# A change to a kernel

A Trainium2 kernel in Tile. Each change is traced through the code before it is run; then its result is given, and at the end why.

## The inputs

From the reference program:

~~~python
D_MODEL = 2048
BATCH = 1
SEQ = 256
DEPTH = 2
DEC_BATCH = 8
DEC_SEQ = 4
PAST_LEN = 2048
PAGE_SIZE = 128
N_MIXERS = 2
N_POOL_LAYERS = (DEPTH + 1) // 2
N_RET_LAYERS = DEPTH // 2
POOL_WINDOWS = (2, 4, 8, 16)
POOL_GROUPS = len(POOL_WINDOWS)
POOL_GW = D_MODEL // POOL_GROUPS
POOL_BUF = max(POOL_WINDOWS) - 1
RET_HEADS = 8
RET_DK = D_MODEL // RET_HEADS
RET_DV = 2 * RET_DK
RET_QK = RET_HEADS * RET_DK
RET_V = RET_HEADS * RET_DV
RET_CHUNK = 128
ROPE_BASE = 10000.0
FFN_DIM = 5632
CONV_W = 3
PLE_DIM = 256
EPS = 1e-6
kernel_name = "hybrid_pool_retention_decoder_step"
F32 = jnp.float32
_drawn_inputs = setup_inputs
def setup_inputs(seed: int = 0) -> dict:
    key = jax.random.key(seed)
    ks = jax.random.split(key, 24)
    nrm = jax.random.normal
    F2 = 2 * FFN_DIM
    return {
        "x_prompt": nrm(ks[0], (BATCH, SEQ, D_MODEL), F32),
        "x_sample": nrm(ks[1], (DEC_BATCH, DEC_SEQ, D_MODEL), F32),
        "p_prompt": nrm(ks[2], (DEPTH, BATCH, SEQ, PLE_DIM), F32),
        "p_sample": nrm(ks[3], (DEPTH, DEC_BATCH, DEC_SEQ, PLE_DIM), F32),
        "state_pool": nrm(ks[4], (N_POOL_LAYERS, DEC_BATCH, POOL_BUF, D_MODEL), F32),
        "state_ret": 0.1 * nrm(ks[5], (N_RET_LAYERS, DEC_BATCH, RET_HEADS, RET_DK, RET_DV), F32),
        "state_conv": nrm(ks[6], (DEPTH, DEC_BATCH, CONV_W - 1, F2), F32),
        "norm_mix": 1.0 + 0.02 * nrm(ks[7], (DEPTH, D_MODEL), F32),
        "norm_ffn": 1.0 + 0.02 * nrm(ks[8], (DEPTH, D_MODEL), F32),
        "norm_ple": 1.0 + 0.02 * nrm(ks[9], (DEPTH, D_MODEL), F32),
        "norm_final": 1.0 + 0.02 * nrm(ks[10], (D_MODEL,), F32),
        "pool_w": nrm(ks[11], (N_POOL_LAYERS, POOL_GROUPS, POOL_GW, POOL_GW), F32) * POOL_GW ** -0.5,
        "pool_scale": 0.5 + 0.05 * nrm(ks[12], (N_POOL_LAYERS, D_MODEL), F32),
        "ret_w_in": nrm(ks[13], (N_RET_LAYERS, D_MODEL, 2 * RET_QK + 2 * RET_V), F32) * D_MODEL ** -0.5,
        "ret_w_out": nrm(ks[14], (N_RET_LAYERS, RET_V, D_MODEL), F32) * RET_V ** -0.5,
        "ffn_w_up": nrm(ks[15], (DEPTH, D_MODEL, F2), F32) * D_MODEL ** -0.5,
        "ffn_conv_w": 0.5 * nrm(ks[16], (DEPTH, CONV_W, F2), F32),
        "ffn_conv_b": 0.01 * nrm(ks[17], (DEPTH, F2), F32),
        "ffn_w_down": nrm(ks[18], (DEPTH, FFN_DIM, D_MODEL), F32) * FFN_DIM ** -0.5,
        "ple_w_proj": nrm(ks[19], (DEPTH, PLE_DIM, D_MODEL), F32) * PLE_DIM ** -0.5,
        "ple_w_gate": nrm(ks[20], (DEPTH, D_MODEL, D_MODEL), F32) * D_MODEL ** -0.5,
    }
def setup_inputs(seed=0):
    import zlib
    import numpy as np
    out = dict(_drawn_inputs(seed))
    spreads = {}
    factors = {'norm_ple': 27.82, 'norm_final': 8.196, 'ffn_conv_b': 6.863}
    for name, (base, spread) in spreads.items():
        noise = np.random.default_rng([zlib.crc32(name.encode()), seed]).standard_normal(out[name].shape)
        drawn = base * np.exp(spread * noise) if base else spread * noise
        out[name] = __import__('jax').numpy.asarray(drawn.astype(out[name].dtype))
    for name, factor in factors.items():
        out[name] = (out[name] * factor).astype(out[name].dtype)
    return out
~~~

## The kernel

This version passes the check below. Parts that the changes do not touch are left out, as marked.

~~~python
from collections import deque
from contextlib import ExitStack
import numpy as np
import concourse.bass as bass
import concourse.tile as tile
from concourse import mybir
from concourse._compat import with_exitstack
F32 = mybir.dt.float32
F32R = mybir.dt.float32r
I32 = mybir.dt.int32
AF = mybir.ActivationFunctionType
ALU = mybir.AluOpType
MUL, ADD, SUB = ALU.mult, ALU.add, ALU.subtract
D = 2048
# ... lines 15 to 17 left out
NT = NP + NS
# ... lines 19 to 22 left out
DV = 512
# ... lines 24 to 28 left out
S_BUFS = 8
# ... lines 30 to 34 left out
PIECE = 1500.0
# ... lines 36 to 38 left out
def _constants():
# ... lines 40 to 44 left out
    for w, win in enumerate(WINDOWS):
# ... lines 46 to 50 left out
        for b in range(8):
            for t in range(4):
                n = 4 * b + t
                for j in range(t - win + 1, t + 1):
                    if j >= 0:
                        pc[4 * b + j, w, n] += 1 / win
                    elif w < 3:
# ... lines 58 to 97 left out
        self.pre, self.after, self.done = pre, after, done
# ... lines 99 to 101 left out
def trunk_kernel(ctx: ExitStack, tc: tile.TileContext, I: dict, O: dict):
    nc = tc.nc
    V, A, T, SP, GP = nc.vector, nc.scalar, nc.tensor, nc.sync, nc.gpsimd
# ... lines 105 to 108 left out
    free = deque(banks)
    kept = [0]
    def sbank():
        return free.popleft()
    def release(b):
        free.append(b)
# ... lines 115 to 117 left out
    x = cst.tile([128, KT, NT], F32, name="x")
    xh = cst.tile([128, KT, NT], F32R, name="xh")
    xl = cst.tile([128, KT, NT], F32R, name="xl")
    rb = cst.tile([128, NT], F32, name="rb")
    rtok = cst.tile([128, 3], F32, name="rtok")
    ssq = cst.tile([128, 3], F32, name="ssq")
    acc = cst.tile([128, NT], F32, name="acc")
# ... lines 125 to 130 stand in the diff
    class Op:
        __slots__ = ("eng", "cost", "fn", "nb", "key", "dep", "end", "late")
        def __init__(self, eng, cost, fn, nb=0, key=None, dep=(), late=0.0):
            self.eng, self.cost, self.fn, self.nb, self.key, self.dep, self.end = eng, cost, fn, nb, key, dep, 0.0
            self.late = late
    def charge(e, cost, at=0.0):
        t = clk[e] = max(clk[e], at) + cost
        return t
    def ov(n, fn, **kw):
        return Op("V", (n + 66) / 0.96, fn, **kw)
    def oa(n, fn, ptr=0, **kw):
        return Op("A", n / 1.2 + 93 * (1 + ptr), fn, **kw)
    def op_(cost, fn, **kw):
        return Op("P", cost, fn, **kw)
    def wait(n):
        return Op("W", n, None)
    def note(k):
        return Op("N", 0, lambda: ready.add(k))
    def chained(c):
        for a, b in zip(c, c[1:]):
            b.dep = (a,)
        return c
    def skew(chains):
# ... lines 154 to 156 left out
        for t in range(len(chains) + max(len(c) for c in chains) - 1):
            for i, c in enumerate(chains):
                if 0 <= t - i < len(c):
                    out.append(c[t - i])
        return out
    def fits(q):
        op = q[0]
        return op.nb <= len(free) - kept[0] and (op.key is None or op.key in ready)
    def inputs(op):
        return max((d.end for d in op.dep), default=0.0) + LAT + op.late
    def run(q):
        op = q.popleft()
        if op.eng in clk:
            op.end = charge(op.eng, op.cost, max(inputs(op), clk["P"] if op.eng != "P" else 0.0))
        if op.fn:
            op.fn()
    def timely(op):
        if op.eng == "N":
            return True
        if op.eng == "P":
            return inputs(op) <= clk["P"]
        return inputs(op) <= clk["P"] + SLACK and clk[op.eng] <= clk["P"] + SLACK
    def drain(q):
        if q and q[0].eng == "W":
            q[0].cost -= 1
            if q[0].cost > 0:
                return
            q.popleft()
        pe = 0
        while q and q[0].eng != "W" and fits(q) and timely(q[0]) and pe < 900:
            if q[0].eng == "P":
                pe += q[0].cost
            run(q)
# ... lines 190 to 200 stand in the diff
        while not cond():
            step()
    def force_key(k):
        force(lambda: k in ready)
    def flush():
        while main or side:
            step()
# ... lines 208 to 216 left out
    def rms_r():
        V.tensor_scalar(ssq, ssq, 1.0 / D, EPS, MUL, ADD)
# ... lines 219 to 225 left out
    def split_hl(hi, lo, src):
        A.copy(hi, src)
        V.tensor_tensor(lo, src, hi.bitcast(F32), SUB)
    def ssq_ops(M):
        if M == 0:
            return [oa(NT, lambda: A.activation(acc, x[:, M], AF.Square))]
# ... lines 232 to 235 left out
        return chained([oa(NT, square), ov(NT, lambda: V.tensor_tensor(acc, acc, sq[0], ADD))])
    def xg_ops(M, ph):
# ... lines 238 to 241 left out
        return chained([oa(NT, lambda: A.activation(xh[:, M], x[:, M], AF.Copy, scale=g), 1), ov(NT, low)])
    def norm_ops(ph, dep=()):
# ... lines 244 to 263 left out
        def keep():
            A.copy(rb, c[0][:, :NT])
            release(c[0])
            ready.add(("rb", ph))
        first = [op_(500, ssum, nb=1, dep=dep), Op("V", 2200, root)]
        if ph == PH_FINAL:
            return chained(first)
        return chained(first + [Op("V", 500, spread), op_(900, bcast, nb=1), oa(NT, keep)])
    lag = []
    def finalize(M, ph):
        a, b = ssq_ops(M), xg_ops(M, ph)
        main.extend([a[0], b[0]])
        main.extend(lag)
        lag[:] = [b[1]] + a[1:]
        if M == 15:
            main.extend(lag)
            last = tuple(lag)
            lag.clear()
            main.extend(norm_ops(ph, last))
# ... lines 283 to 293 left out
        st = ExitStack()
        phase_stack[0] = st
        return st.enter_context(tc.tile_pool(name=name, bufs=1))
    class PoolPhase:
        def loads(self):
            p = self.p = new_pool("poolp")
            t = lambda n, s: p.tile(s, F32, name=n)
            xp = I["x_prompt"][0]
            self.x0, self.x1, self.x4 = t("x0", [128, D]), t("x1", [128, D]), t("x4", [128, 512])
            self.sb, self.sbb = t("sb", [128, D]), t("sbb", [120, 512])
            self.pq, self.pc = t("pq", [128, 4, 272]), t("pc", [128, 6, 32])
            self.prow, self.gbc, self.sqs = t("prow", [128, 128]), t("gbc", [32, D]), t("sqs", [128, D // 2])
            self.sel, self.rsel = t("sel", [128, 2, 128]), t("rsel", [128, 2])
            self.xe, self.ge, self.g4 = t("xe", [120, 256]), t("ge", [120, 256]), t("g4", [128, 512])
            g0 = I["norm_mix"][0]
            x4 = I["x_sample"].rearrange("b t (c f) -> c (b t) f", c=4)
            for i, t in enumerate((self.x0, self.x1)):
                for h in range(2):
                    c = slice(h * (D // 2), (h + 1) * (D // 2))
                    if i == h == 1:
                        for j in range(4):
                            SP.dma_start(self.x4[32 * j:32 * j + 32], x4[j])
                        SP.dma_start(self.pc, I["pc"])
                    SP.dma_start(t[:, c], xp[128 * i:128 * i + 128, c])
                    if i == h == 0:
                        SP.dma_start(ident, I["ident"])
            for a, r in (("norm_mix", 0), ("norm_ffn", 32), ("norm_ple", 64)):
                GP.dma_start(self.prow[r:r + 32], I[a].rearrange("l (k c) -> (l k) c", c=128))
            GP.dma_start(self.prow[96:112], I["norm_final"].rearrange("(k c) -> k c", c=128))
            GP.dma_start(self.prow[112:128], I["pool_scale"].rearrange("l (k c) -> (l k) c", c=128))
            SP.dma_start(self.pq[:, 0], I["pq"][:, 0])
            SP.dma_start(self.sb[0:32], I["x_sample"].rearrange("b t d -> (b t) d"))
            SP.dma_start(self.gbc, g0.partition_broadcast(32))
            SP.dma_start(self.sb[32:88, 0:512], I["state_pool"][0, :, 8:15, 0:512])
            SP.dma_start(self.pq[:, 1], I["pq"][:, 1])
            SP.dma_start(self.sb[32:88, 512:2048], I["state_pool"][0, :, 8:15, 512:2048])
            for i in range(2):
                dma(i)
            SP.dma_start(self.pq[:, 2:4], I["pq"][:, 2:4])
            SP.dma_start(self.sbb, I["state_pool"][0, :, :, 1536:2048])
            for i in range(2, RAW_BUFS):
                dma(i)
            SP.dma_start(self.sel, I["sel"])
            SP.dma_start(self.xe, xp[241:256].rearrange("t (e c) -> (t e) c", e=8))
            for t in range(15):
                SP.dma_start(self.ge[8 * t:8 * t + 8], g0.rearrange("(e c) -> e c", e=8))
            for j in range(4):
                SP.dma_start(self.g4[32 * j:32 * j + 32], g0[512 * j:512 * j + 512].partition_broadcast(32))
        def start(self):
            V.memset(ones, 1.0)
            V.memset(ssq, 1.0)
            for i in range(4):
                if i == 3:
                    A.activation(self.sqs[:, 0:512], self.x4, AF.Square, accum_out=tiny[:, 8:9])
                t = (self.x0, self.x1)[i // 2][:, (i % 2) * (D // 2):(i % 2 + 1) * (D // 2)]
                A.activation(self.sqs[:, 0:D // 2], t, AF.Square, accum_out=tiny[:, 9 + i:10 + i])
# ... lines 350 to 373 left out
            clk["P"] = clk["A"] = clk["V"] = 13500.0
# ... lines 375 to 382 left out
            ops = skew(chains + self.quad(1))
            for n, op in enumerate(ops):
# ... lines 385 to 391 left out
        def direct(self, ops):
            for n, op in enumerate(ops):
                q = deque([op])
                run(q)
                if op.eng == "P" and n >= 4:
# ... lines 397 to 408 left out
        def weigh(self, gi):
            w = self.pq[:, gi]
            self.rdy = [
                oa(144, lambda: A.activation(w[:, 0:144], w[:, 0:144], AF.Copy, scale=rtok[:, 0:1]), 1),
                ov(128, lambda: V.tensor_scalar(w[:, 144:272], w[:, 144:272], rtok[:, 1:2], None, MUL))]
            return list(self.rdy)
        def sbg(self, gi):
            c = slice(512 * gi, 512 * gi + 512)
            return [ov(512, lambda: V.tensor_tensor(self.sb[0:32, c], self.sb[0:32, c], self.gbc[0:32, c], MUL))]
        def quad(self, gi):
            chains = []
            for M in range(4 * gi, 4 * gi + 4):
# ... lines 421 to 442 left out
                chains.append([op_(700 if gi < 3 else 850, prod, nb=1), Op("A", 480, high), Op("V", 440, low)])
                chains[-1][0].dep = tuple(self.rdy)
            return chains
        def last(self):
# ... lines 447 to 457 left out
            def out():
# ... lines 459 to 461 left out
                GP.dma_start(O["pool_s"][0, :, 0:11, :], I["state_pool"][0, :, 4:15, :])
                ready.add("rows")
            main.extend(chained([op_(250, factors, nb=1), Op("V", 150, keep), Op("V", 900, rows)]) + [Op("N", 0, out)])
        def build(self):
            for gi in range(4):
# ... lines 467 to 480 left out
                groups.append(Group(
                    4, wparts(I["pool_w"][0, gi], 0, 0),
                    lambda k, gi=gi: xmov(4 * gi + k),
                    lambda k, gi=gi, need=need: need(4 * gi + k), evac, pre, None, done))
    class FfnPhase:
        def __init__(self, l, ph, nxt):
            self.l, self.ph, self.nxt = l, ph, nxt
        def start(self):
            force(lambda: not side and "rows" in ready)
# ... lines 490 to 500 left out
            for s in range(3):
                SP.dma_start(cst_[:, s], I["ffn_conv_w"][l, s].rearrange("(m c) -> m c", c=128))
            SP.dma_start(cst_[:, 3], I["ffn_conv_b"][l].rearrange("(m c) -> m c", c=128))
            src = I["state_conv"][l].rearrange("b s (j k c) -> (b s) j k c", k=8, c=128)
# ... lines 505 to 523 left out
            side.append(wait(24))
            side.extend(skew([[op_(350, conv_t, nb=1), oa(352, conv_c)]] + [
                [op_(450, lambda j0=j0, j1=j1: state_t(j0, j1), nb=1),
                 oa(512, lambda j0=j0, j1=j1: state_c(j0, j1))] for j0, j1 in ((0, 4), (4, 8), (8, 11))]))
            side.append(note(("conv", l)))
# ... lines 529 to 539 left out
        def up_done(self, q, up, n):
            U, cv, l = self.U, self.cv, self.l
            s0 = 4 * (n % 2)
            mt0 = 4 * q + (FT if up else 0)
# ... lines 544 to 546 left out
            main.append(oa(64, lambda: A.copy(
                uv[:, :, :, 0:2], self.sc[:, mt0:mt0 + 4].rearrange("p q (b t) -> p q b t", t=2))))
            def chain(i):
# ... lines 550 to 553 left out
                def c0():
                    c[0] = self.p.tile([128, 306], F32, tag="cu" if up else "cg", name="c", bufs=4)
                    if not up:
# ... lines 557 to 570 left out
                def lo():
                    V.tensor_tensor(self.hl[:, hs], hf[0], self.hh[:, hs].bitcast(F32), SUB)
                    ready.add(("h", l, 4 * q + i))
                ops = [oa(304, c0, 2), ov(304, lambda: c1(1)), ov(304, lambda: c1(0))]
                if not up:
                    return ops + [oa(304, gate)]
                return ops + [ov(360, prod), oa(NT, lambda: A.copy(self.hh[:, hs], hf[0])), ov(NT, lo)]
            main.extend(skew([chain(i) for i in range(4)]))
            main.append(oa(64, lambda: A.copy(
                self.uls[:, mt0:mt0 + 4].rearrange("p q (b t) -> p q b t", t=2), uv[:, :, :, 4:6])))
            main.append(oa(8, lambda: A.copy(
                self.ulp[:, :, mt0:mt0 + 4].rearrange("p t q -> p q t"), U[:, s0:s0 + 4, 256:258])))
            main.append(note(("u", l, n)))
            if up and q == 10:
                main.append(Op("N", 0, self.tail_state))
        def tail_state(self):
# ... lines 587 to 605 left out
            def pc():
                up = self.p.tile([88, 2, 128], F32, name="ulpt")
                A.copy(up, c["p"][:88, 0:256].rearrange("p (s c) -> p s c", s=2))
                release(c["p"])
                for s in range(2):
                    GP.dma_start(O["conv_p"][l, 0, s].rearrange("(m c) -> m c", c=128), up[:, s])
            side.append(wait(2))
            side.extend(skew([[op_(450, lambda j0=j0, j1=j1: st(j0, j1), nb=1),
                               oa(512, lambda j0=j0, j1=j1: sc(j0, j1))]
                              for j0, j1 in ((0, 4), (4, 8), (8, 11))] + [[op_(250, pt, nb=1), oa(256, pc)]]))
        def build(self):
            l = self.l
            wu, wd = I["ffn_w_up"][l], I["ffn_w_down"][l]
# ... lines 619 to 621 left out
            def up_quad(q, up):
# ... lines 623 to 625 left out
                groups.append(Group(
                    KT, wparts(wu, 0, 512 * q + (FFN if up else 0)), xmov, xneed(self.ph),
                    lambda m, ps: self.up_evac(m, ps, n), pre, None,
                    lambda: self.up_done(q, up, n)))
            quads = [range(max(0, 2 * c - 1), 2 * c + 1) for c in range(6)]
            def down(c):
                kt = range(4 * quads[c][0], 4 * quads[c][-1] + 4)
                for mq in range(4):
# ... lines 634 to 638 left out
                    groups.append(Group(
# ... lines 640 to 649 left out
    class PlePhase:
        def __init__(self, l, ph, nxt):
            self.l, self.ph, self.nxt = l, ph, nxt
        def start(self):
            force(lambda: not side and ("u", self.l, 21) in ready)
# ... lines 655 to 658 left out
            SP.dma_start(pt, I["p_prompt"][l, 0].rearrange("(k p) c -> p k c", p=128))
            SP.dma_start(pts, I["p_sample"][l].rearrange("b t c -> (b t) c"))
# ... lines 661 to 672 left out
            side.append(wait(18))
            side.extend(skew([[op_(300, lambda k=k: tr(k), nb=1),
                               oa(NT, lambda k=k: A.copy(self.ph_[:, k], c[k][:, :NT])),
                               ov(NT, lambda k=k: lo(k))] for k in range(2)]))
            side.append(note(("p", l)))
            if self.nxt == PH_FINAL:
                self.sq = p.tile([128, 4, NT], F32, name="sqf")
                self.yt = p.tile([128, 2, D], F32, name="yt")
                self.ys = p.tile([32, D], F32, name="ys")
        def build(self):
            l, nxt = self.l, self.nxt
            wg, we = I["ple_w_gate"][l], I["ple_w_proj"][l]
            def fin_ops(M):
# ... lines 686 to 702 left out
                return chained([oa(NT, scale, 1), op_(330, tr, nb=1), oa(450, keep)])
            def finish():
# ... lines 705 to 709 left out
                for m in range(4):
                    M = 12 + m
                    fx.append(self.p.tile([128, NT], F32, tag="fx", name="fx", bufs=4))
# ... lines 713 to 720 left out
                for m in range(4):
                    ps = sbank()
                    tp.append(ps)
# ... lines 724 to 732 left out
            def fin_out():
                yp = O["y_p"][0]
                for k in range(2):
                    for h in range(2):
# ... lines 737 to 741 left out
                        SP.dma_start(yp[128 * k:128 * k + 128, c], self.yt[:, k, c])
                V.tensor_scalar(self.ys, self.ys, rtok[:32, 2:3], None, MUL)
                SP.dma_start(O["y_s"].rearrange("b t d -> (b t) d"), self.ys)
            for mq in range(4):
# ... lines 746 to 752 left out
                def eev(m, ps, mq=mq):
# ... lines 754 to 761 left out
                    main.append(ov(NT, lambda: V.tensor_tensor(x[:, M], x[:, M], sg[:, m], ADD)))
                    if M == 15:
                        main.append(note("x15"))
                    a = ssq_ops(M)
                    b = xg_ops(M, nxt) if mq == 3 else []
                    main.append(a[0])
                    main.extend(b[:1])
                    main.extend(lag)
                    lag[:] = a[1:] + b[1:]
                    if M == 15:
                        main.extend(lag)
                        last = (a[-1],)
                        lag.clear()
                        main.extend(norm_ops(nxt, last))
                def edone(mq=mq):
# ... lines 777 to 782 left out
                    main.extend(skew([ssq_ops(M) for M in quad]))
                    main.extend(skew([fin_ops(M) for M in quad]))
                def after(j, mq=mq):
                    if mq == 3 and nxt != PH_FINAL and j < 6:
                        a, b = xg_ops(2 * j, nxt), xg_ops(2 * j + 1, nxt)
                        main.extend([a[0], b[0], a[1], b[1]])
                groups.append(Group(KT, wparts(wg, 0, 512 * mq), xmov, xneed(self.ph), gev,
                                    self.start if mq == 0 else None, after))
                groups.append(Group(2, wparts(we, 0, 512 * mq),
                                    lambda k: (self.ph_[:, k], self.pl_[:, k]),
                                    lambda k: force_key(("p", l)), eev, done=edone))
    class RetPhase:
        def rope(self):
            V.tensor_tensor(self.cos, self.cos, rb, MUL)
            V.tensor_tensor(self.sin, self.sin, rb, MUL)
            ready.add("rope")
        def start(self):
            force(lambda: not side and "x15" in ready)
# ... lines 801 to 803 left out
            main.append(Op("V", 700, self.rope, key=("rb", PH_RET)))
            SP.dma_start(self.cos, I["cos"])
            SP.dma_start(self.sin, I["sin"])
            self.kd = t("kd", [128, HEADS, 2])
            self.bm = t("bm", [128, 4])
            GP.dma_start(self.kd, I["kd"])
            GP.dma_start(self.bm, I["bm"])
            self.hh, self.hl = t("rhh", [128, 8, NT], F32R), t("rhl", [128, 8, NT], F32R)
            self.qb = t("qb", [128, 2, 544], F32R)
            GP.memset(self.qb.bitcast(F32), 0.0)
            self.mv = t("mv", [128, 3, 2])
            V.memset(self.mv, 1.0)
            self.fm = t("fm", [128, 4, NT])
            self.qk = t("qk", [128, 2, 2, NT])
            self.sh, self.sl = t("sch", [128, 384], F32R), t("scl", [128, 384], F32R)
            self.vh, self.vl = t("vth", [128, 2, DV], F32R), t("vtl", [128, 2, DV], F32R)
            self.kh, self.kl = t("kth", [128, 2, DK], F32R), t("ktl", [128, 2, DK], F32R)
            self.sg = t("rsg", [128, 4, NT])
            self.kdf = t("kdf", [128, 2, 32])
            self.qsf = t("qsf", [128, 2, 32])
            self.ksr = t("ksr", [128, DK])
            self.vsf = t("vsf", [128, 4, 32])
            self.vst = t("vst", [128, DV], F32R)
# ... lines 827 to 830 left out
            self.on2 = t("on2", [128, DV])
# ... lines 832 to 834 left out
            self.nb = t("nb", [128, 3])
            self.vv = t("vv", [128, 3])
        def tl(self, tag, shape, bufs, dt=F32):
            return self.p.tile(shape, dt, tag=tag, name=tag, bufs=bufs)
# ... lines 839 to 842 left out
        def qk_done(self, h):
# ... lines 844 to 847 left out
            self.hd = self.tl("hd", [128, 352], 1)
            SP.dma_start(self.hd, I["hd"][h])
            fm = self.fm
            f = fm.rearrange("p (a b) n -> p a b n", b=2)
            def mul(i):
                if i == 0:
                    self.t2 = self.tl("t2", [128, 4 * NT], 1).rearrange("p (a n) -> p a n", a=4)
# ... lines 855 to 858 left out
            def add(i):
                s = self.t2.rearrange("p (a b) n -> p a b n", b=2)
                if i == 0:
                    V.tensor_tensor(self.qk[:, :, 0], f[:, :, 0], s[:, :, 1], SUB)
                else:
                    V.tensor_tensor(self.qk[:, :, 1], f[:, :, 1], s[:, :, 0], ADD)
                    ready.add(("fmq", h))
            for i in range(2):
                main.append(Op("V", 1340, lambda i=i: mul(i)))
            self.rot = [Op("V", 670, lambda i=i: add(i)) for i in range(2)]
            main.extend(self.rot)
            main.append(Op("N", 0, lambda: self.attention(h)))
        def v_evac(self, m, ps, h):
# ... lines 872 to 875 left out
            if m == 3:
                ready.add(("v", h))
        def g_evac(self, m, ps, h):
# ... lines 879 to 881 left out
            def sil():
                A.activation(self.sg[:, m], self.sg[:, m], AF.Silu)
                if m == 3:
                    ready.add(("g", h))
            main.append(oa(NT, sil))
        def attention(self, h):
            g = GAMMA[h]
            q, k = self.qk[:, 0], self.qk[:, 1]
            qs, ks = q[:, :, 256:288], k[:, :, 256:288]
            st = {}
            dm, gx, sk, ds = (self.hd[:, a:b] for a, b in ((0, 256), (256, 288), (288, 320), (320, 352)))
            bc = lambda t: t.unsqueeze(1).broadcast_to([128, 2, 32])
            def where(n):
                return 2 * (n % 4) + n // 8, (n // 4) % 2
            def load_s(n):
                b, kk = where(n)
                st["S", n] = self.tl("S", [128, DV], S_BUFS)
                SP.dma_start(st["S", n], I["state_ret"][0, b, h, 128 * kk:128 * kk + 128])
                ld = Op("D", 0, None)
                ld.end = charge("D", PIECE / 2, clk["P"]) + 2000
                o[f"sh{n}"].dep += (ld,)
            def loads(n0, n1):
                for n in range(n0, n1):
                    load_s(n)
            qv = [self.qb[:, kk].rearrange("p (b c) -> p b c", c=68) for kk in range(2)]
            qsrc = [self.qsf[:, kk].rearrange("p (b t) -> p b t", t=4) for kk in range(2)]
            def kr_():
                st["kr"] = self.tl("kr", [128, 2, 32], 1, F32R)
                A.copy(st["kr"], self.kdf)
            oct_ = lambda t: t.rearrange("p a (r t) -> p (a r) t", t=8)
            kr = lambda: oct_(st["kr"].bitcast(F32))
            kdf = oct_(self.kdf)
            ops, o = [], {}
            def add(name, op, deps=""):
                op.dep = op.dep + tuple(o[d] for d in deps.split())
                o[name] = op
                ops.append(op)
                return op
            o["rot"] = self.rot[1]
            ops.append(Op("N", 0, lambda: loads(0, S_BUFS)))
            pairs = lambda t: t.rearrange("p (r t) -> p r t", t=8)
            stk = self.tl("stk", [128, 512], 1)
            kst = stk[:, 0:256].rearrange("p (a c t) -> p a c t", c=4, t=8)
            krp = stk[:, 256:512].rearrange("p (k r c t) -> p k r c t", k=2, r=4, c=4)
            vsk = stk.rearrange("p (a c t) -> p a c t", c=4, t=8)
            def krep():
                for kk in range(2):
                    A.copy(krp[:, kk], pairs(ks[:, kk]).unsqueeze(2).broadcast_to([128, 4, 4, 8]))
            add("krp", Op("A", 400, krep), "rot")
            add("qsf", ov(64, lambda: V.tensor_tensor(self.qsf, qs, bc(gx), MUL)))
            add("kdf", ov(64, lambda: V.tensor_tensor(self.kdf, ks, bc(sk), MUL)))
# ... lines 933 to 938 left out
            def mask():
                ps = st["sc"]
                f = st["sf"] = self.tl("t2", [128, 4 * NT], 1)[:, 0:384]
# ... lines 942 to 958 left out
            add("sc", op_(1300, scores, nb=1), "rot")
            add("qh0", oa(32, lambda: A.copy(qv[0][:, :, 0:4], qsrc[0])), "qsf")
            add("qh1", oa(32, lambda: A.copy(qv[1][:, :, 0:4], qsrc[1])))
            add("kr", oa(64, kr_), "kdf")
            add("ktr", op_(430, ktrans, nb=1))
            add("ql0", ov(32, lambda: V.tensor_tensor(qv[0][:, :, 32:36], qsrc[0], qv[0][:, :, 0:4].bitcast(F32), SUB)), "qh0")
            add("ql1", ov(32, lambda: V.tensor_tensor(qv[1][:, :, 32:36], qsrc[1], qv[1][:, :, 0:4].bitcast(F32), SUB)), "qh1")
            add("kst0", oa(128, lambda: A.copy(kst[:, :, 0:2], kr().unsqueeze(2).broadcast_to([128, 8, 2, 8]))), "kr")
            add("kst2", ov(64, lambda: V.tensor_tensor(kst[:, :, 2], kdf, kr(), SUB)), "kr")
            add("kst3", ov(64, lambda: V.tensor_tensor(kst[:, :, 3], kdf, kr(), SUB)))
            add("mask", Op("V", 560, mask), "sc")
            add("kd0", oa(256, lambda: kdec(0), 1), "ktr")
            add("kd1", oa(256, lambda: kdec(1), 1))
            add("mh", oa(384, lambda: A.copy(self.sh, st["sf"])), "mask")
            add("kl0", ov(256, lambda: kdecl(0)), "kd0")
            add("kl1", ov(256, lambda: kdecl(1)), "kd1")
            add("ml", ov(384, lambda: V.tensor_tensor(self.sl, st["sf"], self.sh.bitcast(F32), SUB)), "mh")
# ... lines 976 to 984 left out
                V.tensor_tensor(self.ssf, st["st"][:, 256:288], ds, MUL)
                release(st["st"])
            add("stk", op_(1100, stacks, nb=1), "kst0 kst3")
            add("ksr", oa(256, lambda: A.copy(self.ksr, st["st"][:, 0:256])), "stk")
            add("ssf", ov(32, smask), "stk")
            ops.append(note(("qk", h)))
            add("ssh", oa(32, lambda: A.copy(self.ssh, self.ssf)), "ssf")
            add("ssg", ov(32, lambda: V.tensor_scalar(self.ssg, self.ssh.bitcast(F32), self.bm[:, 3:4], None, MUL)), "ssh")
            add("sss", ov(32, lambda: V.scalar_tensor_tensor(self.sss, self.ssf, self.bm[:, 2:3], self.ssg, MUL, ADD)), "ssg")
            add("km0", ov(256, lambda: km_(0)), "ksr")
            add("km1", ov(256, lambda: km_(1)))
            def vr_():
                st["vr"] = self.tl("vr", [128, 4, 32], 1, F32R)
# ... lines 998 to 1006 left out
            def vkeepl(mt):
# ... lines 1008 to 1010 left out
                if mt == 1:
                    ready.add(("fmv", h))
            def vstack():
                ps = st["vs"] = sbank()
                for m in range(4):
                    to_tr(ps[:, 128 * m:128 * m + 128], vsk[:, 4 * m:4 * m + 4].rearrange("p r c t -> p (r c t)"), 128)
# ... lines 1017 to 1019 left out
            def vh_():
                A.copy(vsk[:, :, 0], vr())
                A.copy(vsk[:, :, 2], vr())
            def vl_():
                V.tensor_tensor(vsk[:, :, 1], vsf, vr(), SUB)
                V.tensor_tensor(vsk[:, :, 3], vsf, vr(), SUB)
            add("vr", oa(128, vr_, key=("v", h)))
            add("vt0", op_(430, lambda: vtrans(0), nb=1))
            add("vt1", op_(430, lambda: vtrans(1), nb=1))
            add("vh", Op("A", 400, vh_), "vr")
            add("vl", Op("V", 400, vl_), "vr")
            add("vk0", oa(512, lambda: vkeep(0), 1), "vt0")
            add("vk1", oa(512, lambda: vkeep(1), 1), "vt1")
            add("vl0", ov(512, lambda: vkeepl(0)), "vk0")
            add("vl1", ov(512, lambda: vkeepl(1)), "vk1")
            add("vst", op_(430, vstack, nb=1), "vh vl")
            add("vsk", oa(512, vskeep), "vst")
            on = [None, None, self.on2]
            def oprompt(i):
                o = st["o", i] = sbank()
                for mt in range(i + 1):
                    c = slice(128 * (i + mt), 128 * (i + mt) + 128)
                    three(o, (self.sh[:, c], self.sl[:, c]), (self.vh[:, mt], self.vl[:, mt]), mt == 0, mt == i)
            def okeep(i):
                on[i] = self.tl("on", [128, DV], 2)
# ... lines 1045 to 1050 left out
            def pstate(kk):
                if kk == 0:
                    st["so"] = self.tl("t2", [128, 4 * NT], 1)[:, 0:2 * DV].rearrange("p (k v) -> p k v", k=2)
# ... lines 1054 to 1058 left out
            def pkeep(kk):
                A.copy(st["so"][:, kk], st["p", kk])
                release(st["p", kk])
                if kk == 1:
                    GP.dma_start(O["ret_p"][0, 0, h].rearrange("(k p) v -> p k v", p=128), st["so"])
                    ready.add(("pst", h))
            def sh_(b, kk):
                st["sh", b, kk] = self.tl("Sh", [128, DV], 3, F32R)
                A.copy(st["sh", b, kk], st["S", b][:, kk])
            def sl_(b, kk):
                st["sl", b, kk] = self.tl("Sl", [128, DV], 3, F32R)
                V.tensor_tensor(st["sl", b, kk], st["S", b][:, kk], st["sh", b, kk].bitcast(F32), SUB)
            def km_(par):
                st["km", par] = self.tl("Km", [128, DK], 2, F32R)
                V.tensor_scalar(st["km", par], self.ksr, self.bm[:, par:par + 1], None, MUL)
            def upd(par, kk):
                for r in range(4):
                    rows = slice(32 * r, 32 * r + 32)
                    ps = st["u", 2 * r + par, kk] = sbank()
                    T.matmul(ps, st["km", par][rows, 128 * kk:128 * kk + 128], self.vst[rows], start=True, stop=True)
            def snew(n):
                b, kk = where(n)
                V.scalar_tensor_tensor(st["S", n], st["S", n], g ** 4, st["u", b, kk], MUL, ADD)
                release(st["u", b, kk])
                GP.dma_start(O["ret_s"][0, b, h, 128 * kk:128 * kk + 128], st["S", n])
            def outer(n):
                b, kk = where(n)
                if n % 4 == 0:
                    st["os"] = sbank()
                o = st["os"]
                lq = self.qb[:, kk, 64 * b:64 * b + 64]
                T.matmul(o[:64], lq, st["sh", n], start=n % 4 == 0, stop=False)
                T.matmul(o[:64], lq, st["sl", n], start=False, stop=n % 4 == 3)
                if n == 0:
                    T.matmul(o[:32], self.sss, self.vst, start=False, stop=False)
            def osum(u):
                if u == 0:
                    A.copy(self.on2[:64], st["os"][:64])
                else:
                    V.tensor_tensor(self.on2[:64], self.on2[:64], st["os"][:64], ADD)
                release(st["os"])
# ... lines 1100 to 1109 stand in the diff
                    V.tensor_tensor(st["sl", n], st["S", n], st["sh", n].bitcast(F32), SUB)
                add(f"sl{n}", ov(512, lo), f"sh{n}")
            add("op0", op_(650, lambda: oprompt(0), nb=1), "vl0 ml")
            half(0)
            add("op1", op_(1300, lambda: oprompt(1), nb=1), "vl1")
            add("ok0", oa(512, lambda: okeep(0)), "op0")
            half_lo(0)
            add("ok1", oa(512, lambda: okeep(1)), "op1")
            add("ps0", op_(1300, lambda: pstate(0), nb=1), "kl1 vl1")
            half(1)
            add("gs0", ov(580, lambda: gstat(0)), "ok0")
            add("ps1", op_(1300, lambda: pstate(1), nb=1))
            add("pk0", oa(512, lambda: pkeep(0)), "ps0")
# ... lines 1123 to 1147 stand in the diff
                rsqrt(self.rs, self.vv, tiny[:, 4:7])
                V.scalar_tensor_tensor(self.nb, self.mv[:, :, 0], -1.0, self.rs, MUL, MUL)
            def gnorm(i):
                n = 32 if i == 2 else 128
                A.activation(on[i][:n], on[i][:n], AF.Identity, bias=self.nb[:n, i:i + 1], scale=self.rs[:n, i:i + 1])
            def otrans(m):
                c = slice(128 * m, 128 * m + 128)
# ... lines 1155 to 1159 left out
                V.tensor_tensor(self.sg[:, m], st["ot", m][:, :NT], self.sg[:, m], MUL)
                release(st["ot", m])
            def hlo(m):
                hs = 4 * (h % 2) + m
                V.tensor_tensor(self.hl[:, hs], self.sg[:, m], self.hh[:, hs].bitcast(F32), SUB)
                ready.add(("rh", h, m))
                if m == 3:
                    ready.add(("hid", h))
            add("gs2", ov(580, lambda: gstat(2)))
# ... lines 1169 to 1175 stand in the diff
                         ov(NT, lambda m=m: hlo(m))] for m in range(4)])
            hid[0].dep = (o["gn2"],)
            ops += hid
            side.extend(ops)
        def build(self):
            wi, wo = I["ret_w_in"][0], I["ret_w_out"][0]
            need = xneed(PH_RET)
            def gA(h):
                def parts(k):
                    r = slice(128 * k, 128 * k + 256)
                    return [(wi[r, DK * h:DK * h + DK], 0, 256), (wi[r, D + DK * h:D + DK * h + DK], 256, 512)]
                groups.append(Group(KT, parts, xmov, need, lambda m, ps: self.qk_evac(m, ps, h),
                                    self.start if h == 0 else None, None, lambda: self.qk_done(h), "A"))
            def gB(h):
                groups.append(Group(KT, wparts(wi, 0, 2 * D + DV * h), xmov, need,
                                    lambda m, ps: self.v_evac(m, ps, h), eng="A"))
            def gC(h):
                groups.append(Group(KT, wparts(wi, 0, 2 * D + HEADS * DV + DV * h), xmov, need,
                                    lambda m, ps: self.g_evac(m, ps, h)))
            def gO(h):
                for mq in range(4):
# ... lines 1197 to 1201 left out
                    groups.append(Group(4, wparts(wo, DV * h, 512 * mq),
# ... lines 1203 to 1213 left out
    ret = RetPhase()
# ... lines 1215 to 1222 left out
    def dma(i):
# ... lines 1224 to 1227 left out
        for ap, c0, c1 in g.parts(2 * j):
            SP.dma_start(t[:, :, c0:c1], ap.rearrange("(k p) c -> p k c", p=128))
        there[i] = charge("D", PIECE, clk["P"]) + 2000
    def split_hi(i):
        if i < len(pieces):
            h = wp.tile([128, 2, 512], F32R, tag="hi", name="hi", bufs=SPLIT_BUFS)
            A.copy(h, raw[i])
            spl[i] = h
            there[i] = charge("A", 950, max(clk["P"], there[i])) + LAT
    def split_lo(i):
        if i < len(pieces):
# ... lines 1239 to 1242 left out
            there[i] = charge("V", 1135, max(clk["P"], there[i])) + LAT
    there = {}
    with tc.manual_schedule():
        pool.loads()
        pool.start()
        for i, (g, j) in enumerate(pieces):
# ... lines 1249 to 1258 left out
            clk["P"] = max(clk["P"], there.pop(i))
            for m in range(4):
# ... lines 1261 to 1269 left out
                charge("P", TICK)
                if m == 2:
                    split_lo(i + AHEAD)
                if last:
                    g.evac(m, ps)
                    release(ps)
                    charge(g.eng, 400, clk["P"] + LAT)
                    if m == 3 and g.done:
# ... lines 1278 to 1283 stand in the diff
_INS = ["x_prompt", "x_sample", "p_prompt", "p_sample", "state_pool", "state_ret", "state_conv",
        "norm_mix", "norm_ffn", "norm_ple", "norm_final", "pool_w", "pool_scale", "ret_w_in", "ret_w_out",
        "ffn_w_up", "ffn_conv_w", "ffn_conv_b", "ffn_w_down", "ple_w_proj", "ple_w_gate"]
_OUTS = [("y_p", (1, 256, 2048)), ("y_s", (8, 4, 2048)), ("pool_p", (1, 1, 15, 2048)),
         ("pool_s", (1, 8, 15, 2048)), ("ret_p", (1, 1, 8, 256, 512)), ("ret_s", (1, 8, 8, 256, 512)),
         ("conv_p", (2, 1, 2, 11264)), ("conv_s", (2, 8, 2, 11264))]
def kernel(**inputs):
    import concourse.bacc as _bacc
# ... lines 1292 to 1294 left out
    arrays, I, O = {}, {}, {}
    data = {n: np.asarray(inputs[n]) for n in _INS}
    data.update(_constants())
    for n, a in data.items():
        a = np.ascontiguousarray(a)
        arrays["in_" + n] = a
        I[n] = nc.dram_tensor("in_" + n, a.shape, mybir.dt.from_np(a.dtype), kind="ExternalInput").ap()
    for n, s in _OUTS:
        O[n] = nc.dram_tensor("out_" + n, s, F32, kind="ExternalOutput").ap()
    with _tile.TileContext(nc) as tc:
        trunk_kernel(tc, I, O)
    r = _run(nc, [arrays], core_ids=[0])
    return tuple(r.results[0]["out_" + n] for n, _ in _OUTS)
~~~

## The check

Each version is built for the chip and then run in the instruction-level simulator with its race detector on. The run must end, and the outputs must be finite and agree with the reference within bounds. A version can fail by a data race, a semaphore race, a deadlock, NaN or inf, wrong values, a read of memory that it has not written, or a refusal by the build. The simulator fills memory that was never written with NaN and refuses most reads of bytes that still belong to an earlier tile. Tile gives a tile its slot at its first write; tiles of one tag take their slots in the order in which the code first writes them, while other ready work may be reordered; a deadlock over slots is found when the kernel is built. The race detector takes semaphore waits and drains, with what follows from them, as order. Queue order serves between TensorE's matmuls and transposes, except in the row-tile case below; on another engine it does not order a compute instruction's write after an earlier compute instruction's read, whatever the distance. It also counts as data races, when nothing orders them, two engines on one PSUM bank and 32-partition quadrant, reads included; two matmuls from different row tiles of one tiling mode into one bank and quadrant; and two Pool instructions in which different Q7 cores both read or both write the same 16 partitions, the cores being counted from each operand's start partition. A wait on an engine's compute instruction covers its earlier compute instructions. Most reads of SBUF or PSUM bytes last written under another tensor's name are refused, padding included.

## Change 1, to the kernel above

~~~diff
--- before.py
+++ after.py
@@ -125,6 +125,7 @@
     diag = acc
     main = deque()
     side = deque()
+    back = deque()
     ready = set()
     xphase = [None] * KT
     clk = {"P": 0.0, "V": 0.0, "A": 0.0, "D": 0.0}
@@ -190,11 +191,15 @@
     def tick():
         drain(main)
         drain(side)
+        drain(back)
     def step():
+        print('STEP main', len(main), 'side', len(side))
         if main and fits(main):
             run(main)
         elif side and fits(side):
             run(side)
+        elif back:
+            run(back)
         else:
             raise RuntimeError("nothing can run")
     def force(cond):
@@ -1100,10 +1105,15 @@
             def fold():
                 V.tensor_tensor(self.on2[:32], self.on2[:32], self.on2[32:64], ADD)
             def half(n):
+                if n >= S_BUFS:
+                    def load():
+                        load_s(n)
+                        ready.add(("S", h, n))
+                    back.append(Op("P", 0, load, dep=(o[f"sn{n - S_BUFS}"],), late=3500.0))
                 def hi():
                     st["sh", n] = self.tl("Sh", [128, DV], 3, F32R)
                     A.copy(st["sh", n], st["S", n])
-                add(f"sh{n}", oa(512, hi), f"out{n - 3}" if n >= 3 else "")
+                add(f"sh{n}", oa(512, hi, key=("S", h, n) if n >= S_BUFS else None), f"out{n - 3}" if n >= 3 else "")
             def half_lo(n):
                 def lo():
                     st["sl", n] = self.tl("Sl", [128, DV], 3, F32R)
@@ -1123,25 +1133,19 @@
             half_lo(1)
             add("gs1", ov(580, lambda: gstat(1)), "ok1")
             add("pk1", oa(512, lambda: pkeep(1)), "ps1")
-            def unit(u):
+            def new_state(n):
+                add(f"sn{n}", ov(512, lambda: snew(n)), f"up{n // 4}")
+            for u in range(4):
                 for n in range(4 * u, 4 * u + 4):
+                    if u > 0:
+                        new_state(n - 4)
                     add(f"out{n}", op_(460 + (230 if n == 0 else 0), lambda n=n: outer(n), nb=0 if n % 4 else 1),
                         f"sl{n}" + (" sss vsk" if n == 0 else ""))
-                    if n in (6, 10):
-                        m = n // 4 - 1
-                        add(f"ld{m}", Op("P", 0, lambda: loads(4 * m + S_BUFS, 4 * m + S_BUFS + 4), late=3500.0), f"sn{4 * m + 3}")
                     if n < 14:
                         half(n + 2)
                         half_lo(n + 2)
-                add(f"os{u}", (oa if u == 0 else ov)(512, lambda: osum(u)), f"out{4 * u + 3}")
-            def update(u):
-                add(f"up{u}", op_(430, lambda: upd(u // 2, u % 2), nb=4), "km1 vsk")
-                for n in range(4 * u, 4 * u + 4):
-                    add(f"sn{n}", ov(512, lambda n=n: snew(n)), f"up{u}")
-            for u in range(4):
-                unit(u)
-                if u < 3:
-                    update(u)
+                add(f"os{u}", (oa if u == 0 else ov)(512, lambda u=u: osum(u)), f"out{4 * u + 3}")
+                add(f"up{u}", op_(430, lambda u=u: upd(u // 2, u % 2), nb=4), "km1 vsk")
             add("fold", ov(512, fold), "os3")
             def grs():
                 V.tensor_scalar(self.vv, self.mv[:, :, 1], EPS, None, ADD)
@@ -1169,7 +1173,8 @@
             add("grs", Op("V", 2200, grs))
             for i in range(3):
                 add(f"gn{i}", oa(512, lambda i=i: gnorm(i), 2), "grs")
-            update(3)
+            for n in range(12, 16):
+                new_state(n)
             hid = skew([[op_(330, lambda m=m: otrans(m), nb=1, key=("g", h)),
                          ov(NT, lambda m=m: hmul(m)),
                          oa(NT, lambda m=m: A.copy(self.hh[:, 4 * (h % 2) + m], self.sg[:, m])),
@@ -1278,6 +1283,7 @@
                         g.done()
                 if m == 3 and g.after:
                     g.after(j)
+                if j == 0 and m == 3: print('G', i, int(clk['P']), len(main), len(side), 'free', len(free))
                 tick()
         flush()
         phase_stack[0].close()
~~~

### Trace

1. The diff, hunk by hunk.
 - A new Python queue `back = deque()`; no chip memory.
 - `tick()` also calls `drain(back)`; `step()` prints, and runs `back` when neither `main` nor `side` fits.
 - `half(n)`: for `n >= S_BUFS` (8), a load of S tile n (tag `S`, 8 slots, [128, 512] F32) goes on `back`, with `dep` on `sn{n-8}` and `late=3500.0`. `sh{n}` gets the key `("S", h, n)`.
 - The unit loop: `ld0` and `ld1` leave `side`; `sn{n-4}` now precedes `out{n}`; `up{u}` follows `os{u}`. This touches the 4 banks of `upd` and the one bank of `st["os"]`.
 - At the tail, `update(3)` becomes `new_state(12..15)`.
 - A print at each first piece.

2. Names when the ops are built. `half(n + 2)` reaches n+2 = 8 at n = 6 and reads `o["sn0"]`. `new_state(n - 4)` ran for n = 4, 5, 6, so sn0, sn1 and sn2 exist. At the last such trip, n = 13, `half(15)` reads `sn7`, and sn0 to sn9 exist. `sn0` names `up0`, added at the end of u = 0. No KeyError arises.

3. Indices of the update. For n = 4, `where(4)` gives b = 0, kk = 1. `up1` calls `upd(0, 1)`, which fills `st["u", 0, 1]`, `["u", 2, 1]`, `["u", 4, 1]` and `["u", 6, 1]`. `snew(4)` to `snew(7)` read exactly these. For n = 12, b = 1, kk = 1, and `up3` calls `upd(1, 1)`. The bound lambdas `lambda u=u` carry the right u. The pairing closes.

4. Banks. `up0` takes 4 banks, `snew(0)` releases one with `release(st["u", b, kk])`, then `out4` takes one with `nb=1`. By `out7` all four update banks are back, and `os1` releases its own. The peak on the side queue is 4. How the group loop takes its own banks is in omitted lines, so the total cannot be formed; the order of release before request within `side` is sound.

5. Slots of `Sh` and `Sl`, 3 each. `half(n + 2)` comes after `out{n}`, and tile n+2 reuses the slot of n-1, whose reader `out{n-1}` is already earlier in the list. The order in `side` is kept, so this closes.

6. The load on `back`. In the old code `ld0` stood in `side` after `sn3`, because `update(0)` was added before unit 1, and after `out6`. One queue runs from the front, so `loads(8, 12)` was always emitted after `snew(0)` to `snew(3)`. Question: does `dep=(o["sn0"],)` keep that order across two queues?
 - `fits` tests only `op.nb <= len(free) - kept[0]` and the key. The back op has nb = 0 and no key.
 - `timely` for eng "P" returns `inputs(op) <= clk["P"]`.
 - `inputs` is `max((d.end for d in op.dep), default=0.0) + LAT + op.late`.
 - `Op.__init__` sets `end` to 0.0, and for `sn0` only `run` changes it.
 So for a `sn0` that has not run, `inputs` is 0 + LAT + 3500. `clk["P"]` was set to 13500.0 in the pool phase and only grows, with two layers' groups charged before retention attention. The unseen value of LAT is a latency against a clock far past this. An unrun dependency counts as finished at time zero, so the op is timely at once.

7. First trip for head 0. `qk_done` puts `Op("N", 0, lambda: self.attention(h))` on `main`. When it runs, `attention` puts eight loads, n = 8 to 15, on `back` and then does `side.extend(ops)`. The same `tick` runs `drain(side)`. If `side` is empty, its first entry is the N op `loads(0, 8)`, which emits S0 to S7 and fills all 8 slots; then some early ops such as `krp` may run. `sn0` cannot be among them: it follows `op0`, `vk0` and the `vr` op with `key=("v", h)`, and that key is set only by `v_evac` of group gB, which has not yet been computed. Then `drain(back)` meets load 8. Its cost is 0, so `pe < 900` never stops the loop, and loads 8 to 15 are all emitted here, provided `0 <= len(free) - kept[0]`. The use of `kept` is omitted; a later tick in which any banked op fits gives the same result, still ahead of `sn0`, whose predecessors with `nb=1` need a stricter test.

8. What this emission asks of the slots. `load_s(8)` calls `self.tl("S", [128, DV], S_BUFS)` and then `SP.dma_start(st["S", 8], ...)`. The first write of S8 needs the slot of S0. S0 is released after all its accessors: the copy in `hi`, the subtraction in `lo`, `snew(0)` in place, and the `GP.dma_start` to `ret_s`. All of these are written later in the code, under `tc.manual_schedule()`, whose order is the written one.

9. Can a later instruction still free S0 while SP stands at S8? `snew(0)` reads the bank filled by `upd`, which reads `self.vst`, derived from `self.vsf` after the V projection of head 0. That projection needs weight pieces of gB, which `dma(i)` loads by `SP.dma_start(t[:, :, c0:c1], ...)`. A bounded number, RAW_BUFS, was prefetched; every later piece is issued by SP behind the stalled S8 load. gB has KT = 16 row tiles in pairs, hence 8 pieces, and later groups follow. Under `tc.manual_schedule()` SP keeps the written order, so the SP queue stands. In the written order S8 stands before S0's accessors, and S9 to S15 repeat it.

10. Later heads. With `side` still holding the previous head's ops, `drain(back)` can even emit S8 before `loads(0, 8)` of that head; the same fault with the order mixed further. The `("S", h, n)` keys guard only the consumer `sh{n}`, not the load against `sn{n-8}`.

11. The new branch `elif back: run(back)` also ignores the dependency: `run` only computes a time from `end`. The prints touch no memory. `flush` ignores `back`, but the keys on `sh{n}` force its ops to run first.

12. Weighing. The bank order, indices and Sh/Sl slots close. The S load does not: a dependency across queues is only a cost estimate, and an unrun op reads as ended at 0.0. S8 to S15 are therefore written before any user that frees S0 to S7, with the weights queued behind them. Eight slots cannot hold sixteen live tiles. The forecast is a deadlock over the `S` slots, found at the build; a read of a tile already overwritten is the less likely form.

Verdict before the run: it deadlocks (chance of passing: 5 in 100).

### Result

The version deadlocked.

~~~text
DeadlockException: Deadlock detected!
Tile S_11447 (needed by I-11448, InstDMACopy from kernel.py::904) is waiting for a slot of tag 'S' (without tag= or offset=, a tile's tag is its name) of pool 'ret' (bufs=8); all of that tag's slots are held by S_11431, S_11433, S_11435, S_11437, S_11439, S_11441, S_11443, S_11445.
If the tiles on a line above must be live at the same time, raise bufs= for their tag or give some of them another tag.
  line 1310, in kernel: with _tile.TileContext(nc) as tc:
~~~

## Trying a fix

Steps 6 to 8 found this: `S_11447`, written by I-11448, is the ninth `S` tile, and `S_11431` to `S_11445` are the eight held. The load needs a real gate on `snew(n - S_BUFS)`, in `drain(back)` and also in the unguarded `elif back` of `step`.

~~~diff
--- before.py
+++ after.py
@@ -199,5 +199,5 @@
         elif side and fits(side):
             run(side)
-        elif back:
+        elif back and fits(back):
             run(back)
         else:
@@ -1087,4 +1087,5 @@
                 release(st["u", b, kk])
                 GP.dma_start(O["ret_s"][0, b, h, 128 * kk:128 * kk + 128], st["S", n])
+                ready.add(("sn", h, n))
             def outer(n):
                 b, kk = where(n)
@@ -1110,5 +1111,5 @@
                         load_s(n)
                         ready.add(("S", h, n))
-                    back.append(Op("P", 0, load, dep=(o[f"sn{n - S_BUFS}"],), late=3500.0))
+                    back.append(Op("P", 0, load, key=("sn", h, n - S_BUFS), dep=(o[f"sn{n - S_BUFS}"],), late=3500.0))
                 def hi():
                     st["sh", n] = self.tl("Sh", [128, DV], 3, F32R)
~~~

Load n is now written only after the store of tile n-8, so at most eight `S` tiles are live. `sh8` follows `sn2` in `side`, and `sh15` follows `sn9`, so each awaited load already has its key and `step` can run it. Keys carry `h`, so a later head's loads wait too. What remains is bank pressure: `up3` now holds four banks until `sn12` to `sn15`, though no printed op between them asks for one. Chance of passing: 83 in 100.

The patched version passed the check.

The run confirms that keying the load on `snew` closes the slot deadlock; the patched version was not run on a chip. The patch cures the fault and keeps `back`, the early `sn` ops and single loads. The new test in `elif back` was not tried alone, and the root in `inputs`, where an unrun op still reads as ended at 0.0, could be mended too.

## Why change 1 failed

The deciding rule, from the message, is that a tile beyond its tag's `bufs` waits for a holder's release, and here the releasing users come later in the written order and, by step 9, need weights that SP loads behind the waiting load. A `dep` does not hold an op until the op that it names has been emitted: the shared queue did so before the change, and a key in `ready` does so in the patch.

The kernel before the change has the same `end` default, but there `ld0` stood in `side` behind `sn3`, so the queue itself kept the order.

On a chip. The build stops while the instructions are being ordered, so no program exists and nothing reaches a chip.

The trace in hindsight. Step 6 decided it, by reading an unrun dependency as ended at 0.0; steps 7 and 8 carried it to the slots.

One statement in step 6 is false: "two layers' groups charged before retention attention". There is one pool layer and one retention layer, and retention is the second, so layer 0's groups and retention's own first group come before it. The bound of 13500 suffices without it for any `LAT` up to 10000.

Steps 4, 6 and 7 rested on left-out lines (the group loop's banks, LAT, `kept`). Step 7's claim that gB was not yet computed, and step 9's weight stall, were not shown by the message, which names only tag `S`. Step 10's mixed order in later heads was not shown by the failing build; in the patched version a key that carries `h` rules it out. Step 11's open branch now asks `fits(back)` as well.

To carry over. When a load moves from one emission queue to another, check whether its dependency is tested as having been emitted or only as an estimated time whose default already counts as past; then count the slots at the first write.
